# A change to a kernel

A Trainium2 kernel in Tile. Each change is traced through the code before it is run; then its result is given, and at the end why.

## The inputs

From the reference program:

~~~python
D_MODEL = 1024
BATCH = 1
SEQ = 256
DEPTH = 1
CHUNK = 64
Q_BLOCK = 128
MEM_LEN = 256
EPS = 1e-6
DA_HEADS = 4
DA_QK_DIM = D_MODEL // 16
DA_V_DIM = 2 * DA_QK_DIM
DA_QK_COLS = DA_HEADS * 2 * DA_QK_DIM
DA_WIDTH = DA_HEADS * DA_V_DIM
GLA_HEADS = 4
GLA_K_DIM = D_MODEL // 16
GLA_V_DIM = D_MODEL // 8
GLA_QK_COLS = GLA_HEADS * GLA_K_DIM
GLA_WIDTH = GLA_HEADS * GLA_V_DIM
GLA_GATE_RANK = 16
GLA_TAU = 16.0
MIX_WIDTH = DA_WIDTH + GLA_WIDTH
IN_WIDTH = 2 * DA_QK_COLS + DA_WIDTH + 2 * GLA_QK_COLS + 2 * GLA_WIDTH + GLA_GATE_RANK
CROSS_HEADS = 4
CROSS_DIM = D_MODEL // CROSS_HEADS
N_GROUPS = 4
EXPERTS_PER_GROUP = 8
N_EXPERTS = N_GROUPS * EXPERTS_PER_GROUP
TOP_K = 2
D_EXPERT = D_MODEL // 2
EXPERT_BLOCK = 128
HEAD_DIM = 64
MOBA_HEADS = 8
MOBA_BLOCK = 256
MOBA_TOPK = 3
MOBA_Q_CHUNK = 8
DSA_HEADS = 8
DSA_TOPK = 256
DSA_Q_CHUNK = 16
IDX_HEADS = 8
IDX_DIM = 64
X_HEADS = 4
X_HEAD_DIM = 128
ROPE_THETA = 10000.0
RMS_EPS = 1e-6
N_BRANCH = 3
NEG_INF = -jnp.inf
def setup_inputs(seed=0):
    out = dict(first_inputs(seed))
    for name, value in second_inputs(seed + 1).items():
        if name != "x":
            out[name + "_2"] = value
    return out
def setup_inputs(seed=0):
    import zlib
    import numpy as np
    out = dict(_drawn_inputs(seed))
    spreads = {}
    factors = {'da_q_norm': 3.73,
     'lambda_k2': 5.096,
     'da_out_norm': 2.812,
     'gla_gate_b': 3.104,
     'gla_out_norm': 3.799,
     'norm_cross': 8.0,
     'norm_mem': 8.0,
     'cross_q_norm': 8.0,
     'cross_k_norm': 6.621,
     'b_group': 8.0,
     'b_expert': 4.527,
     'g_in_2': 7.54,
     'b_merge_2': 8.0,
     'g_mem_2': 8.0,
     'g_final_2': 2.67}
    for name, (base, spread) in spreads.items():
        noise = np.random.default_rng([zlib.crc32(name.encode()), seed]).standard_normal(out[name].shape)
        drawn = base * np.exp(spread * noise) if base else spread * noise
        out[name] = __import__('jax').numpy.asarray(drawn.astype(out[name].dtype))
    for name, factor in factors.items():
        out[name] = (out[name] * factor).astype(out[name].dtype)
    return out
~~~

## The kernel

This version passes the check below. Parts that the changes do not touch are left out, as marked.

~~~python
from contextlib import ExitStack
import numpy as np
import concourse.bass as bass
import concourse.tile as tile
from concourse import mybir
from concourse._compat import with_exitstack
F32 = mybir.dt.float32
F32R = mybir.dt.float32r
BF = mybir.dt.bfloat16
I32 = mybir.dt.int32
U8 = mybir.dt.uint8
OP = mybir.AluOpType
AF = mybir.ActivationFunctionType
AX = mybir.AxisListType
P = 128
T = 256
D = 1024
PSUM = bass.MemoryType.PSUM
NEG = -1e30
LAM_INIT = 0.8 - 0.6
PRIO = 400
V_MIX, V_CROSS, V_MEM, V_FFN, V_IN2, V_MEM2, V_MERGE = 0, 8, 16, 24, 32, 40, 48
V_DAQ, V_DAK, V_DAO, V_GLAO, V_CQ, V_CK = 72, 73, 74, 75, 76, 78
NVEC = 80
C_ID, C_U, C_IOTA, C_ROW, C_ONE, C_COS, C_SIN, C_CAUS = 0, 128, 256, 320, 321, 449, 577, 705
NCST = 961
M_TRI, M_BLK, M_MSK, M_PAIR = 0, 384, 640, 896
NMX = 898
def shape_constants():
# ... lines 30 to 32 left out
    same = (i[:, None] // 64) == (i[None, :] // 64)
    L = (same & (i[:, None] <= i[None, :])).astype(np.float32)
# ... lines 35 to 55 left out
    m[:, M_MSK + 128:M_MSK + 256] = same & (i[None, :] < i[:, None])
    return c, m
@with_exitstack
def tile_layers(ctx: ExitStack, tc: tile.TileContext, A, out, dbg=None, upto=99):
    nc = tc.nc
    V, S, PE, G, SP = nc.vector, nc.scalar, nc.tensor, nc.gpsimd, nc.sync
    R1, R2, R3, UT, K2A, K2B = 5, 2, 2, 7, 27, 31
    REUSE = dict(reuse_waits="tile")
    const = ctx.enter_context(tc.tile_pool(name="const", bufs=1))
    small = ctx.enter_context(tc.tile_pool(name="small", bufs=4))
    ring1 = ctx.enter_context(tc.tile_pool(name="ring1", bufs=1))
    utp = ctx.enter_context(tc.tile_pool(name="utp", bufs=1))
    wspf = ctx.enter_context(tc.tile_pool(name="wspf", bufs=1))
    kvp = ctx.enter_context(tc.tile_pool(name="kvp", bufs=1))
    pmm = ctx.enter_context(tc.tile_pool(name="pmm", bufs=4, space=PSUM))
    psm = ctx.enter_context(tc.tile_pool(name="psm", bufs=4, space=PSUM))
    st = {"ring2": None, "ring3": None, "n": 0, "floor": 10 ** 9}
    ORDER = ["u"] * 3 + ["2"] * R2 + ["u"] * 2 + ["1"] * R1 + ["u"] * (UT - 5) + ["3"] * R3
    def unit(dt=F32):
        if st["ring2"] is None:
            return ring1.tile([P, 2048], dt, tag="w1", name="w1", bufs=R1)
        r = ORDER[st["n"] % len(ORDER)]
        st["n"] += 1
        if r == "3" and st["ring3"] is None:
            return unit(dt)
        if r == "u":
            return ut((P, 2048), dt)
        if r == "1":
            return ring1.tile([P, 2048], dt, tag="w1", name="w1", bufs=R1)
        if r == "2":
            return st["ring2"].tile([P, 2048], dt, tag="w2", name="w2", bufs=R2)
        return st["ring3"].tile([P, 2048], dt, tag="w3", name="w3", bufs=R3)
    def mmp(shape=(P, 512)):
        return pmm.tile(list(shape), F32, tag="mm", name="mm")
    def smp(shape=(P, 512)):
        return psm.tile(list(shape), F32, tag="sm", name="sm")
    def tiny(n, dt=F32):
        return small.tile([P, n], dt, tag=f"t{n}", name=f"t{n}", bufs=8)
    def k2(shape=(P, 512), dt=F32):
        return st["k2"].tile(list(shape), dt, tag="k2", name="k2")
    def ut(shape=(P, 2048), dt=F32, name="ut"):
        return utp.tile(list(shape), dt, tag="ut", name=name, bufs=UT)
    def kv():
        return kvp.tile([P, 512], F32, tag="kv", name="kv", bufs=4)
    def dump(name, ap):
        if dbg is not None and name in dbg:
            SP.dma_start(dbg[name], ap)
    def open_layer(n, k2n, wn):
        st["k2"] = tc.alloc_tile_pool(name="k2" + n, bufs=k2n, **REUSE)
        st["wsp"] = tc.alloc_tile_pool(name="wsp" + n, bufs=wn, **REUSE)
    def close_layer():
        for k in ("wsp", "k2"):
            st[k].release()
    h = const.tile([P, 2, D], F32, name="h")
    vec_r = const.tile([NVEC, P], F32, name="vec_r")
    cst = const.tile([P, NCST], F32, name="cst")
    for b in range(2):
        for tt in range(2):
            SP.dma_start(h[:, tt, b * 512:(b + 1) * 512], A["x"][tt * P:(tt + 1) * P, b * 512:(b + 1) * 512])
    S.dma_start(vec_r, A["vecs"])
    S.dma_start(cst[:, :P], A["cst"][:, :P])
    mx = tc.alloc_tile_pool(name="mx", bufs=1, **REUSE)
    open_layer("a", K2A, 2)
    cstm = mx.tile([P, NMX], F32, name="cstm")
    wgr = mx.tile([P, 128], F32, name="wgr")
    gwx = mx.tile([17, 256], F32, name="gwx")
    lamv = mx.tile([P, 4, 64], F32, name="lamv")
# ... lines 123 to 127 left out
    U = cst[:, C_U:C_U + P]
    vec = const.tile([P, NVEC], F32, name="vec")
# ... lines 130 to 132 left out
    hb = const.tile([P, 26], F32, name="hb")
# ... lines 134 to 136 left out
    junk_a = const.tile([P, 512], BF, name="junk_a")
    vecn = const.tile([P, 48], F32, name="vecn")
    V.tensor_scalar(vecn, vec[:, :48], -1.0 / 8192, None, op0=OP.mult)
    def col(i):
        return vecn[:, i:i + 1] if i < 48 else vec[:, i:i + 1]
    def rsqrt(ss, mul, n, eps=1e-6):
        x, y, q = tiny(n), tiny(n), tiny(n)
        V.tensor_scalar(x, ss, mul, eps, op0=OP.mult, op1=OP.add)
        G.tensor_scalar(y.bitcast(I32), x.bitcast(I32), -0.5, float(0x5f3759df), op0=OP.mult, op1=OP.add)
        for _ in range(3):
            G.tensor_tensor(q, y, y, op=OP.mult)
            G.tensor_tensor(q, q, x, op=OP.mult)
            G.tensor_scalar(q, q, -0.5, 1.5, op0=OP.mult, op1=OP.add)
            G.tensor_tensor(y, q, y, op=OP.mult)
        return y
    def rsqrt2(x):
        y, q = tiny(2), tiny(2)
        V.tensor_scalar(y.bitcast(I32), x.bitcast(I32), -0.5, float(0x5f3759df), op0=OP.mult, op1=OP.add)
        for f in (3.0, 12.0, 768.0):
            for c in range(2):
                s = slice(c, c + 1)
                V.scalar_tensor_tensor(q[:, s], y[:, s], y[:, s], x[:, s], op0=OP.mult, op1=OP.mult)
            for c in range(2):
                s = slice(c, c + 1)
                V.scalar_tensor_tensor(y[:, s], q[:, s], f, y[:, s], op0=OP.subtract, op1=OP.mult)
        return y
    def row_rs(src, junk):
        p, ss = tiny(4), tiny(2)
        for b in range(2):
            S.activation(junk(), src(0, b), AF.Square, scale=1 / 32, accum_out=p[:, 2 * b:2 * b + 1])
            V.scalar_tensor_tensor(junk(), src(1, b), 1 / 1024, src(1, b), op0=OP.mult, op1=OP.mult,
                                   accum_out=p[:, 2 * b + 1:2 * b + 2])
        V.scalar_tensor_tensor(ss, p[:, 0:2], 1e-6, p[:, 2:4], op0=OP.add, op1=OP.add)
        return rsqrt2(ss)
    def rows4(t=None):
        if t is not None:
            return lambda tt, b: t[:, tt, b * 512:(b + 1) * 512]
        ts = [[k2() for _ in range(2)] for _ in range(2)]
        return lambda tt, b: ts[tt][b]
    def load_rows(src):
        r = rows4()
        for tt in range(2):
            for b in range(2):
                SP.dma_start(r(tt, b), src[tt * P:(tt + 1) * P, b * 512:(b + 1) * 512])
        return r
    junk = lambda: junk_a
    hss = {}
    def residual(ps, blk):
        for tt in range(2):
            hs = h[:, tt, blk * 512:(blk + 1) * 512]
            V.tensor_tensor(hs, ps[tt], hs, op=OP.add)
        if blk == 0:
            hss["p"] = tiny(4)
        for tt in range(2):
            S.activation(junk_a[:, :512], h[:, tt, blk * 512:(blk + 1) * 512], AF.Square, scale=1 / 32,
                         accum_out=hss["p"][:, 2 * blk + tt:2 * blk + tt + 1])
    def h_rs():
        ss = tiny(2)
        V.scalar_tensor_tensor(ss, hss["p"][:, 0:2], 1e-6, hss["p"][:, 2:4], op0=OP.add, op1=OP.add)
        return rsqrt2(ss)
    def scaled(xn, src, rs):
        for b in range(2):
            st["last"] = [V.tensor_scalar(xn(0, b), src(0, b), rs[:, 0:1], None, op0=OP.mult),
                          S.activation(xn(1, b), src(1, b), AF.Copy, scale=rs[:, 1:2])]
        return xn
    def evac_split(hi, lo, ps, g=None):
        if g is None:
            S.activation(hi, ps, AF.Copy)
            V.tensor_tensor(lo, ps, hi.bitcast(F32), op=OP.subtract)
        else:
            S.activation(hi, ps, AF.Copy, scale=g)
            V.scalar_tensor_tensor(lo, ps, g, hi.bitcast(F32), op0=OP.mult, op1=OP.subtract)
    def ut_pair():
        return ut((P, 8, T), F32R, "uh"), ut((P, 8, T), F32R, "ul")
    def feature_major(xn, v0, pair=None):
        uh, ul = pair or ut_pair()
        for q in range(4):
            ps = smp((P, 2, T))
            for tt in range(2):
                for dd in range(2):
                    d = 2 * q + dd
                    PE.transpose(ps[:, dd, tt * P:(tt + 1) * P], xn(tt, d // 4)[:, d % 4 * P:(d % 4 + 1) * P], ident)
            for dd in range(2):
                d = 2 * q + dd
                evac_split(uh[:, d], ul[:, d], ps[:, dd], col(v0 + d))
        return uh, ul
    hsrc = rows4(h)
    def norm_rows():
        return scaled(rows4(), hsrc, h_rs())
    def norm_h(v0):
        return feature_major(norm_rows(), v0)
    def w_units(W, c0, n, k0, nd, dmas=1):
        us = []
        for k in range(k0, k0 + nd, 4):
            u = unit()
            v = u[:, :4 * n].rearrange("p (d n) -> p d n", d=4)
            c = 4 // dmas
            for i in range(0, 4, c):
                SP.dma_start(v[:, i:i + c], W[(k + i) * P:(k + i + c) * P, c0:c0 + n].rearrange("(d p) n -> p d n", p=P))
            us.append(v)
        return us
    def w_split(src, fill):
        d, n = src.shape[1:]
        if fill:
            wh = wspf.tile([P, d * n], F32R, tag="whf", name="whf", bufs=2)
            wl = wspf.tile([P, d * n], F32R, tag="wlf", name="wlf", bufs=2)
        else:
            wh = st["wsp"].tile([P, d * n], F32R, tag="whm", name="whm")
            wl = st["wsp"].tile([P, d * n], F32R, tag="wlm", name="wlm")
        wh = wh.rearrange("p (d n) -> p d n", d=d)
        wl = wl.rearrange("p (d n) -> p d n", d=d)
        with tc.high_priority(offset=0 if fill else max(0, min(PRIO, tc.cur_priority - st["floor"]))):
# ... lines 249 to 251 left out
    def gemm(uT, W, c0, n, form, fill=0, nd=8, ps=None, part=None, us=None):
        uh, ul = uT
        lo, cnt = part or (0, nd)
        nf = n // P if form == "B" else 0
        if ps is None:
            ps = [mmp((P, 2, T)) for _ in range(nf // 2)] if form == "B" else [mmp() for _ in range(2)]
        at = 0
        if us is None:
            us, at = w_units(W, c0, n, lo, cnt), lo
        step = 1 if fill else 2
        for k in range(0, cnt, step):
            wh, wl = w_split(us[(lo + k - at) // 4][:, (lo + k - at) % 4:(lo + k - at) % 4 + step], fill)
            ds_ = [lo + k + dd for dd in range(step)]
            if form == "A":
                for tt in range(2):
                    for dd, d in enumerate(ds_):
                        o, sl = ps[tt][:, :n], slice(tt * P, (tt + 1) * P)
                        PE.matmul(o, uh[:, d, sl], wh[:, dd], start=d == 0, stop=False)
                        PE.matmul(o, uh[:, d, sl], wl[:, dd], start=False, stop=False)
                        PE.matmul(o, ul[:, d, sl], wh[:, dd], start=False, stop=d == nd - 1)
            else:
                for dd, d in enumerate(ds_):
                    for f in range(nf):
                        o, sl = ps[f // 2][:, f % 2], slice(f * P, (f + 1) * P)
                        PE.matmul(o, wh[:, dd, sl], uh[:, d], start=d == 0 and f % 2 == 0, stop=False,
                                  skip_group_check=True)
                        PE.matmul(o, wh[:, dd, sl], ul[:, d], start=False, stop=False, skip_group_check=True)
                        PE.matmul(o, wl[:, dd, sl], uh[:, d], start=False, stop=d == nd - 1, skip_group_check=True)
        return ps
    class Filler:
        def __init__(self, uT, W, c0, form):
            self.a, self.form, self.ps, self.k = (uT, W, c0), form, None, 0
            self.us = w_units(W, c0, 512, 0, 8)
        def run(self, n=8):
            n = min(n, 8 - self.k)
            self.ps = gemm(*self.a, 512, self.form, fill=1, ps=self.ps, part=(self.k, n), us=self.us)
            self.k += n
    def gemm_res(uT, W):
        ps = [None, None]
        for half in range(2):
            for blk in range(2):
                ps[blk] = gemm(uT, W, blk * 512, 512, "A", ps=ps[blk], part=(4 * half, 4))
        for blk in range(2):
            residual(ps[blk], blk)
    W_IN = A["w_in"]
# ... lines 297 to 299 left out
    us = w_units(W_IN, 0, 512, 0, 8, 2)
    SP.dma_start(wgr, A["w_gr"])
    SP.dma_start(gwx, A["gwx"])
    SP.dma_start(cstm, A["cstm"])
    with tc.issue_after(st["last"][0].ins), tc.issue_after(st["last"][1].ins):
        dqps = gemm(u1, W_IN, 0, 512, "B", us=us)
    msk = mx.tile([P, 256], U8, name="msk")
# ... lines 307 to 313 left out
    grT = mx.tile([17, T], F32, name="grT")
# ... lines 315 to 317 left out
    for tt in range(2):
        PE.matmul(zps[:, tt], grT[:, tt * P:(tt + 1) * P], gwx, start=True, stop=True)
    z, az = k2((P, 2, 256)), k2((P, 2, 256))
    S.activation(z, zps, AF.Copy)
    V.scalar_tensor_tensor(az, z, -1.0, z, op0=OP.mult, op1=OP.max)
    S.activation(az, az, AF.Exp, scale=-1.0)
    S.activation(az, az, AF.Ln, bias=1.0)
    la = k2((P, 2, 256))
    V.scalar_tensor_tensor(la, z, 0.0, az, op0=OP.min, op1=OP.subtract)
# ... lines 327 to 331 left out
        V.tensor_scalar(dqT[f], dqps[f], col(V_DAQ), None, op0=OP.mult)
    dkps = gemm(u1, W_IN, 512, 512, "A")
    SP.dma_start(lamv, bass.AP(tensor=A["lam"].tensor, offset=A["lam"].offset, ap=[[0, P], [64, 4], [1, 64]]))
    rq_ps = smp((P, 2, 4, 2))
    for f in range(2):
        for hh in range(2):
            for tt in range(2):
                PE.matmul(rq_ps[:, tt, 2 * f + hh], sqq[f][:, hh, tt * P:(tt + 1) * P],
                          cstm[:, M_PAIR:M_PAIR + 2], start=True, stop=True)
    rq = rsqrt(rq_ps.rearrange("p a b c -> p (a b c)"), 1.0 / 64, 16)
    sc_q, ns_q = tiny(16), tiny(16)
    V.tensor_scalar(sc_q, rq, 0.125, None, op0=OP.mult)
# ... lines 344 to 346 left out
    for tt in range(2):
# ... lines 348 to 351 left out
    for tt in range(2):
        V.tensor_tensor(kn_[tt], dkps[tt].rearrange("p (a b) -> p a b", a=8),
                        rk[:, 8 * tt:8 * tt + 8, None].to_broadcast([P, 8, 64]), op=OP.mult)
    Ex = ut((P, 4, 2, T), name="Ex")
    for tt in range(2):
        for f in range(2):
            ps = smp((P, 3, P))
            PE.matmul(ps, la[:, tt, f * P:(f + 1) * P], tri, start=True, stop=True)
            S.activation(Ex[:, :3, f, tt * P:(tt + 1) * P], ps, AF.Exp)
            S.activation(Ex[:, 3, f, tt * P:(tt + 1) * P], ps[:, 0], AF.Exp, scale=-1.0)
    e_pos, e_run, e_end, e_neg = Ex[:, 0], Ex[:, 1], Ex[:, 2], Ex[:, 3]
    qps = gemm(u1, W_IN, 1536, 512, "B")
    SP.dma_start(cst[:, P:], A["cst"][:, P:])
    memx = load_rows(A["mem"])
    mT = []
    def mem_T():
        mT.extend(feature_major(scaled(memx, memx, row_rs(memx, junk)), V_MEM))
    kT = [kv().rearrange("p (a b) -> p a b", a=2) for _ in range(4)]
    vv = [[None] * 2 for _ in range(2)]
    mf = {}
    def mem_gemm(i, n=8):
        if i not in mf:
            mf[i] = Filler(mT, A["w_ckv"], i * 512, "A")
        mf[i].run(n)
    def mem_keys(blk):
        ps = mf[blk].ps
        ss4 = tiny(4)
        for tt in range(2):
# ... lines 380 to 384 left out
        for tt in range(2):
# ... lines 386 to 388 left out
        for hh in range(2):
# ... lines 390 to 394 left out
            for cc in range(2):
                S.activation(kT[2 * blk + hh][:, cc], pt[:, cc], AF.Copy, scale=col(V_CK + cc))
    def mem_values(blk):
        ps = mf[2 + blk].ps
        for tt in range(2):
            vv[tt][blk] = k2()
            S.activation(vv[tt][blk], ps[tt], AF.Copy)
    dkT = []
    for tt in range(2):
        ps = smp((P, 4, P))
        for hd in range(4):
            PE.transpose(ps[:, hd], kn_[tt][:, 2 * hd:2 * hd + 2].rearrange("p a b -> p (a b)"), ident)
        x = k2((P, 4, P))
        S.activation(x, ps, AF.Copy, scale=col(V_DAK))
        dkT.append(x)
    lt = mx.tile([P, 64], F32, name="lt")
    ld = tiny(2)
# ... lines 412 to 415 left out
    nlam = const.tile([P, 1], F32, name="nlam")
    V.scalar_tensor_tensor(nlam, le[:, 1:2], -LAM_INIT, le[:, 0:1], op0=OP.add, op1=OP.subtract)
    pTd, r8s, smt = [], [], []
    def diff_scores(tt):
# ... lines 420 to 423 left out
        for h0 in range(0, 4, nh):
            pss = [smp((P, nh, nk)) for _ in range(2)]
            for hh in range(nh):
                hd = h0 + hh
                for kt in range(tt + 1):
                    for s in range(2):
                        rs_ = slice(64 * s, 64 * s + 64)
                        PE.matmul(pss[s][:, hh, kt * P:(kt + 1) * P], dqT[hd // 2][rs_, hd % 2, tt * P:(tt + 1) * P],
                                  dkT[kt][rs_, hd], start=True, stop=True)
            for s in range(2):
                big = k2((P, nh, nk))
                for hh in range(nh):
                    hd = h0 + hh
                    V.tensor_tensor_reduce(big[:, hh], pss[s][:, hh], cstm[:, M_BLK + 256 - nk:M_BLK + 256], 1.0, -3e38,
                                           OP.add, OP.max, m8[:, 2 * hd + s:2 * hd + s + 1])
                    sm[hd][s] = big[:, hh]
# ... lines 440 to 455 left out
    def diff_pT(tt):
        pT = []
        for kt in range(tt + 1):
            ps = smp((P, 4, P))
            for hd in range(4):
                PE.transpose(ps[:, hd], smt[tt][hd][0][:, kt * P:(kt + 1) * P], ident)
            p = k2((P, 4, P))
            S.activation(p, ps, AF.Copy)
            pT.append(p)
        pTd.append(pT)
# ... lines 466 to 469 left out
        V.scalar_tensor_tensor(o, qps[0], 0.125, e, op0=OP.mult, op1=OP.mult)
    for o, e in ((kn, e_neg), (kp, e_pos), (kd, e_end)):
        V.tensor_tensor(o, qps[1], e, op=OP.mult)
    gv = [k2() for _ in range(2)]
    vps2 = gemm(u1, W_IN, 2048, 512, "A")
    for tt in range(2):
# ... lines 476 to 478 left out
    for tt in range(2):
        G.memset(aT[tt], 0.0)
        tsl = slice(tt * P, (tt + 1) * P)
        pss = [smp((P, 2, 2, P)) for _ in range(2)]
# ... lines 483 to 491 left out
    for tt in range(2):
        ps = smp((P, 2, P))
# ... lines 494 to 499 left out
    for tt in range(2):
# ... lines 501 to 505 left out
        ps = smp((P, 2, P))
# ... lines 507 to 522 left out
    for tt in range(2):
        o = k2((P, 4, P))
        pss = [smp((P, 2, P)) for _ in range(2)]
# ... lines 526 to 546 left out
    for tt in range(2):
        ps = smp((P, 4, P))
# ... lines 549 to 558 left out
    for tt in range(2):
        t = k2()
        S.activation(t, gps2[tt], AF.Tanh, scale=0.5)
        V.scalar_tensor_tensor(t, t, 1.0, gps2[tt], op0=OP.add, op1=OP.mult)
        gt.append(t)
    da = []
    for tt in range(2):
# ... lines 566 to 573 left out
    def cat(b, src, g, tt):
        ps = smp((P, 4, P))
        for hd in range(4):
            PE.transpose(ps[:, hd], src[:, hd], ident)
        sl = (slice(None), slice(4 * b, 4 * b + 4), slice(tt * P, (tt + 1) * P))
        evac_split(ch[sl], cl[sl], ps, g)
    ch, cl = ut_pair()
    for tt in range(2):
        cat(0, da[tt], hb[:, 24:25], tt)
    for tt in range(2):
# ... lines 584 to 587 left out
    for tt in range(2):
# ... lines 589 to 598 left out
    for blk in range(2):
        ps = gemm(uc, A["w_cq"], blk * 512, 512, "B")
        for f in range(2):
# ... lines 602 to 606 left out
            G.tensor_tensor(x[:, 0], x[:, 0], x[:, 1], op=OP.add)
            sq.append(x[:, 0])
    mem_gemm(2, 4)
    rq_ps = smp((P, 2, 4))
    for hd in range(4):
        for tt in range(2):
            PE.matmul(rq_ps[:, tt, hd:hd + 1], sq[hd][:, tt * P:(tt + 1) * P], ones[:, :1], start=True, stop=True)
    rq = rsqrt(rq_ps.rearrange("p a b -> p (a b)"), 1.0 / 256, 8)
    sc_q, ns_q = tiny(8), tiny(8)
# ... lines 616 to 620 left out
    for hp in range(2):
        for tt in range(2):
            m2, s2, nb, r2 = tiny(2), tiny(2), tiny(2), tiny(2)
            ps = smp((P, 2, T))
            for hh in range(2):
                hd = 2 * hp + hh
                for cc in range(2):
                    PE.matmul(ps[:, hh], qT[hd][:, cc, tt * P:(tt + 1) * P], kT[hd][:, cc], start=cc == 0, stop=cc == 1)
            V.tensor_reduce(m2, ps, axis=AX.X, op=OP.max)
            V.tensor_tensor(nb, m2, ns_q[:, 4 * tt + 2 * hp:4 * tt + 2 * hp + 2], op=OP.mult)
# ... lines 631 to 642 left out
    for hd in range(4):
        ps = smp((P, 2, T))
        for tt in range(2):
            for mt in range(2):
                PE.transpose(ps[:, mt, tt * P:(tt + 1) * P], pt_in[hd][tt][:, mt * P:(mt + 1) * P], ident)
        p = k2((P, 2, T))
        S.activation(p, ps, AF.Copy)
        ps = smp((P, 2, T))
        for dc in range(2):
# ... lines 652 to 655 left out
    gemm_res((oh, ol), A["w_co"])
    dump("h2", h)
    close_layer()
    mx.release()
    if upto <= 2:
        return
    xkT = [kv().rearrange("p (a b) -> p a b", a=2) for _ in range(2)]
    xv = [kv() for _ in range(2)]
    moeb = tc.alloc_tile_pool(name="moeb", bufs=1, **REUSE)
    st["ring2"] = tc.alloc_tile_pool(name="ring2", bufs=1, **REUSE)
    rt = tc.alloc_tile_pool(name="rt", bufs=1, **REUSE)
    def mt(shape, name, dt=F32):
        return moeb.tile([P] + list(shape), dt, name=name)
    def bc(ap, n):
        return ap[:, :, None].to_broadcast([P, 2, n])
    wrt = mt([288], "wrt")
    brt = mt([36], "brt")
    S.dma_start(wrt, A["w_rt"])
    S.dma_start(brt, bass.AP(tensor=A["b_rt"].tensor, offset=A["b_rt"].offset, ap=[[0, P], [1, 36]]))
    xnt = mt([2, D], "xn")
    scaled(rows4(xnt), hsrc, h_rs())
    xn4 = xnt.rearrange("p t (b f k) -> p t b k f", b=2, k=4)
    def xn(tt, d):
        return xn4[:, tt, d // 4, d % 4]
    def rows_T():
        xfT = rt.tile([P, 8, T], F32, tag="xfT", name="xfT")
        for q in range(4):
            ps = smp((P, 2, T))
            for tt in range(2):
                for dd in range(2):
                    d = 2 * q + dd
                    PE.transpose(ps[:, dd, tt * P:(tt + 1) * P], xn(tt, d), ident)
            S.activation(xfT[:, 2 * q], ps[:, 0], AF.Copy, scale=col(V_FFN + 2 * q))
            V.tensor_scalar(xfT[:, 2 * q + 1], ps[:, 1], col(V_FFN + 2 * q + 1), None, op0=OP.mult)
        return xfT
    xfT = rows_T()
    lg = mt([2, 40], "lg")
    G.memset(lg[:, :, 4:8], -3e38)
    vals, vale = mt([2, 8], "vals"), mt([2, 8], "vale")
    G.memset(vals, 3e38)
    G.memset(vale, 3e38)
    lps = smp((P, 2, 36))
    for d in range(8):
        for tt in range(2):
            PE.matmul(lps[:, tt], xfT[:, d, tt * P:(tt + 1) * P], wrt[:, d * 36:(d + 1) * 36], start=d + tt == 0,
                      stop=d == 7, skip_group_check=True)
    V.tensor_tensor(lg[:, :, :4], lps[:, :, :4], brt[:, None, :4].to_broadcast([P, 2, 4]), op=OP.add)
    V.tensor_tensor(lg[:, :, 8:], lps[:, :, 4:], brt[:, None, 4:].to_broadcast([P, 2, 32]), op=OP.add)
    pen, mle, ml2 = mt([2, 8], "pen"), mt([2, 32], "mle"), mt([2, 32], "ml2")
    V.tensor_reduce(vals[:, :, 0:1], lg[:, :, :4], axis=AX.X, op=OP.max)
    for tt in range(2):
        V.match_replace(pen[:, tt], vals[:, tt], lg[:, tt, :8], 1e37)
    V.tensor_scalar(pen, pen, 1e36, NEG, op0=OP.is_lt, op1=OP.mult)
# ... lines 709 to 711 left out
    for tt in range(2):
        V.max(top[:, tt], mle[:, tt])
    V.tensor_copy(vale[:, :, :2], top[:, :, :2])
    for tt in range(2):
        V.match_replace(ml2[:, tt], vale[:, tt], mle[:, tt], 1e37)
    M = mt([2, 32], "M")
    V.tensor_scalar(M, ml2, 1e36, None, op0=OP.is_gt)
    pps = smp((P, 2, 32))
    PE.matmul(pps[:, 0], U, M[:, 0], start=True, stop=True)
    PE.matmul(pps[:, 1], ones, M[:, 0], start=True, stop=False)
    PE.matmul(pps[:, 1], U, M[:, 1], start=False, stop=True)
    pos, over = mt([2, 32], "pos"), mt([2, 32], "over")
    V.scalar_tensor_tensor(pos, pps, 1.0, M, op0=OP.add, op1=OP.mult)
    sel = {}
    def gather(q, half):
        if half == 0:
            Dm = moeb.tile([P, 2, 4, 32], F32, tag="Dm", name="Dm", bufs=2)
# ... lines 729 to 731 left out
            sel[q] = (Dm, moeb.tile([P, 8, P], F32, tag="xg", name="xg", bufs=2))
        Dm, xg = sel[q]
        ps = smp((P, 4, P))
        for dd in range(4):
# ... lines 736 to 738 left out
        for dd in range(4):
            d = 4 * half + dd
            if dd % 2:
                S.activation(xg[:, d], ps[:, dd], AF.Copy, scale=col(V_FFN + d))
            else:
                V.tensor_scalar(xg[:, d], ps[:, dd], col(V_FFN + d), None, op0=OP.mult)
    gather(0, 0)
    eg, se, pg = mt([2, 4], "eg"), mt([2], "se"), mt([2], "pg")
    V.tensor_tensor(eg, lg[:, :, :4], vals[:, :, 0:1].to_broadcast([P, 2, 4]), op=OP.subtract)
    S.activation(eg, eg, AF.Exp)
    V.tensor_reduce(se, eg, axis=AX.X, op=OP.add)
# ... lines 750 to 752 left out
    V.tensor_tensor(gate, gate, M, op=OP.mult)
    V.tensor_reduce(den, gate, axis=AX.X, op=OP.add)
    V.tensor_tensor(den, den, se, op=OP.mult)
    V.reciprocal(pg, den)
    V.tensor_tensor(gate, gate, bc(pg, 32), op=OP.mult)
    V.tensor_scalar(over, pos, 32.5, None, op0=OP.is_gt)
    V.tensor_tensor(over, over, gate, op=OP.mult)
    cps = smp((P, 64))
    for tt in range(2):
        PE.matmul(cps[:32, 0:1], M[:, tt], ones[:, :1], start=tt == 0, stop=tt == 1)
    flag = moeb.tile([32, 1], F32, name="flag")
    V.tensor_scalar(flag, cps[:32, 0:1], 32.5, None, op0=OP.is_gt)
    cps = smp((P, 64))
    PE.matmul(cps[:32, 0:1], U[:32, :32], flag, start=True, stop=True)
    ohr = moeb.tile([32, 32], F32, name="ohr")
    V.tensor_scalar(ohr, iota[:32], cps[:32, 0:1], flag, op0=OP.is_equal, op1=OP.mult)
    cps = smp((P, 64))
    PE.matmul(cps[:1, :32], cst[:32, C_ROW:C_ROW + 1], ohr, start=True, stop=True)
    PE.matmul(cps[:1, 32:33], flag, ones[:32, :1], start=True, stop=True)
    lst = moeb.tile([1, 33], I32, name="lst")
    V.tensor_copy(lst, cps[:1, :33])
    loads, loaded = [], []
    def add_gu(q, k):
        def go(g, j):
            u = unit().rearrange("p (d n) -> p d n", d=4)
            SP.dma_start(u, A[g][4 * q + j, 4 * k * P:(4 * k + 4) * P, :].rearrange("(p d) n -> p d n", p=P))
            return [u]
        loads.extend([lambda g=g, j=j: go(g, j) for g in ("w_e_gate", "w_e_up") for j in range(4)])
    def add_dn(q, k, fine):
        W = A["w_e_down"]
        def go(j):
            u = unit().rearrange("p (c n) -> p c n", c=2)
            SP.dma_start(u, W[4 * q + j, 2 * k * P:2 * (k + 1) * P, :].rearrange("(p c) n -> p c n", p=P))
            return [u]
        def go_fine():
            us = [unit().rearrange("p (c n) -> p c n", c=2) for _ in range(4)]
            for cc in range(2):
                for b in range(2):
                    for j in range(4):
                        SP.dma_start(us[j][:, cc, b * 512:(b + 1) * 512],
                                     W[4 * q + j, 2 * k * P:2 * (k + 1) * P, b * 512:(b + 1) * 512]
                                     .rearrange("(p c) n -> p c n", p=P)[:, cc])
            return us
        loads.extend([go_fine] if fine else [lambda j=j: go(j) for j in range(4)])
    for q in range(8):
        for k in range(2):
            add_gu(q, k)
        for k in range(2):
            add_dn(q, k, fine=q == 7 and k == 1)
    def fetch(n):
        while len(loaded) < n:
            loaded.extend(loads.pop(0)())
    def weights(n):
        st["i"] += n
        fetch(st["i"])
        return loaded[st["i"] - n:st["i"]]
    st["i"] = 0
    fetch(R1 + R2 + UT)
    def silu_mul(o, gp, up, t):
        S.activation(t, gp, AF.Tanh, scale=0.5)
        V.scalar_tensor_tensor(t, t, 1.0, gp, op0=OP.add, op1=OP.mult)
        V.scalar_tensor_tensor(o, t, 0.5, up, op0=OP.mult, op1=OP.mult)
    def experts(q):
        Dm, xg = sel[q]
        gp, up = mmp(), mmp()
        for k in range(2):
            for g, ps in enumerate((gp, up)):
                us = weights(4)
                for dd in range(4):
                    d = 4 * k + dd
                    for j in range(4):
                        PE.matmul(ps[32 * j:32 * j + 32], xg[:, d, 32 * j:32 * j + 32], us[j][:, dd],
                                  start=d == 0, stop=d == 7, tile_position=(0, 32 * j))
                if q == 0 and k == g == 0:
                    gather(0, 1)
            if q < 7:
                gather(q + 1, k)
        t = wspf.tile([P, 512], F32, tag="whf", name="mt", bufs=2)
        silu_mul(t, gp, up, t)
        t4 = t.rearrange("p (k f c) -> p k c f", k=2, c=2)
        ps = smp((P, 4, P))
        for c in range(4):
            PE.transpose(ps[:, c], t4[:, c // 2, c % 2], ident)
        hT = moeb.tile([P, 4, P], F32, tag="hT", name="hT", bufs=2)
        S.activation(hT, ps, AF.Copy)
        V.tensor_tensor(Dm, Dm, gate[:, :, 4 * q:4 * q + 4, None].to_broadcast([P, 2, 4, 32]), op=OP.mult)
        ps = smp((P, 2, P))
        for tt in range(2):
            PE.transpose(ps[:, tt], Dm[:, tt].rearrange("p e s -> p (e s)"), ident)
        DT = moeb.tile([P, 2, P], F32, tag="DT", name="DT", bufs=2)
        V.tensor_copy(DT, ps)
        dn = [mmp(), mmp()]
        for k in range(2):
            us = weights(4)
            for cc in range(2):
                c = 2 * k + cc
                for b in range(2):
                    for j in range(4):
                        PE.matmul(dn[b][32 * j:32 * j + 32], hT[:, c, 32 * j:32 * j + 32],
                                  us[j][:, cc, b * 512:(b + 1) * 512], start=c == 0, stop=c == 3, tile_position=(0, 32 * j))
        o = moeb.tile([P, D], F32, tag="eo", name="eo", bufs=1)
        S.activation(o[:, :512], dn[0], AF.Copy)
        S.activation(o[:, 512:768], dn[1][:, :256], AF.Copy)
        V.tensor_copy(o[:, 768:], dn[1][:, 256:])
        for b in range(2):
            ps = []
            for tt in range(2):
                ps.append(smp())
                PE.matmul(ps[tt], DT[:, tt], o[:, b * 512:(b + 1) * 512], start=True, stop=True)
            if q == 7:
                residual(ps, b)
            else:
                for tt in range(2):
                    hs = h[:, tt, b * 512:(b + 1) * 512]
                    V.tensor_tensor(hs, ps[tt], hs, op=OP.add)
    def overflow():
        n_over = nc.values_load(lst[0:1, 32:33], min_val=0, max_val=15)
        with tc.For_i(0, n_over, 1) as i:
            e = nc.values_load(lst[0:1, bass.ds(i, 1)], min_val=0, max_val=31)
            xfT = rows_T()
            gc = mt([2], "gc")
            V.tensor_copy(gc, over[:, :, bass.ds(e, 1)].rearrange("p a b -> p (a b)"))
            pss = [[mmp((P, 2, T)) for _ in range(2)] for _ in range(2)]
            for g, W in enumerate((A["w_e_gate"], A["w_e_up"])):
                for k in range(4):
                    u = rt.tile([P, 2, 512], F32, tag="ow", name="ow", bufs=2)
                    SP.dma_start(u, W[bass.ds(e, 1), (k // 2) * 512:(k // 2) * 512 + 512, :]
                                 .rearrange("o (p d) n -> p (o d) n", p=P)[:, k % 2 * 2:k % 2 * 2 + 2])
                    for dd in range(2):
                        d = 2 * k + dd
                        for c in range(4):
                            PE.matmul(pss[g][c // 2][:, c % 2], u[:, dd, c * P:(c + 1) * P], xfT[:, d],
                                      start=d == 0 and c % 2 == 0, stop=d == 7, skip_group_check=True)
            hd_ = moeb.tile([P, 4, T], F32, tag="eo", name="eo", bufs=1)
            for f in range(2):
                x = hd_[:, 2 * f:2 * f + 2]
                silu_mul(x, pss[0][f], pss[1][f], x)
            dn = [[mmp() for _ in range(2)] for _ in range(2)]
            for c in range(4):
                u = rt.tile([P, 2, 512], F32, tag="ow", name="ow", bufs=2)
                SP.dma_start(u, A["w_e_down"][bass.ds(e, 1), c * P:(c + 1) * P, :].rearrange("o p (b n) -> p (o b) n", b=2))
                for tt in range(2):
                    for b in range(2):
                        PE.matmul(dn[tt][b], hd_[:, c, tt * P:(tt + 1) * P], u[:, b], start=c == 0, stop=c == 3)
            for tt in range(2):
                for b in range(2):
                    hs = h[:, tt, b * 512:(b + 1) * 512]
                    V.scalar_tensor_tensor(hs, dn[tt][b], gc[:, tt:tt + 1], hs, op0=OP.mult, op1=OP.add)
    m2 = {}
    def mem2_in():
        t = ut((P, 2, D))
        for tt in range(2):
            SP.dma_start(t[:, tt], A["mem_2"][tt * P:(tt + 1) * P])
        m2["x"] = rows4(t)
    def mem2_T():
        m2["T"] = feature_major(scaled(m2["x"], m2["x"], row_rs(m2["x"], junk)), V_MEM2)
    def mem2_k():
        ps = gemm(m2["T"], A["w_mem_kv_2"], 0, 512, "B", fill=1)
        for f in range(2):
            S.activation(xkT[f], ps[f], AF.Copy)
    def mem2_v():
        ps = gemm(m2["T"], A["w_mem_kv_2"], 512, 512, "A", fill=1)
        for tt in range(2):
            S.activation(xv[tt], ps[tt], AF.Copy)
    for q in range(8):
        experts(q)
        if 1 < q < 6:
            (mem2_in, mem2_T, mem2_k, mem2_v)[q - 2]()
        if q == 0:
            fetch(st["i"] + R1 + R2 + UT)
            overflow()
            rt.release()
            st["ring3"] = tc.alloc_tile_pool(name="ring3", bufs=1, **REUSE)
    dump("h3", h)
    for k in ("ring3", "ring2"):
        st[k].release()
    st["ring2"] = None
    moeb.release()
    if upto <= 3:
        return
    open_layer("b", K2B, 2)
    W2 = A["w_in_2"]
    u2 = norm_h(V_IN2)
    def rope(o, ps, tt):
        n = ps.shape[1]
        cos = cst[:, None, C_COS + 64 * tt:C_COS + 64 * tt + 64].to_broadcast([P, n, 64])
        sin = cst[:, None, C_SIN + 64 * tt:C_SIN + 64 * tt + 64].to_broadcast([P, n, 64])
        a, b = k2((P, n, 64)), k2((P, n, 64))
        V.tensor_tensor(a, ps, cos, op=OP.mult)
        V.tensor_tensor(b, ps, sin, op=OP.mult)
        V.tensor_tensor(o[:, :, :32], a[:, :, :32], b[:, :, 32:], op=OP.add)
        V.tensor_tensor(o[:, :, 32:], a[:, :, 32:], b[:, :, :32], op=OP.add)
    def heads(ps):
        return ps.rearrange("p (a b) -> p a b", b=64)
    def roped_T(c0):
        ps = gemm(u2, W2, c0, 512, "A")
        r = []
        for tt in range(2):
            o = k2((P, 8, 64))
            rope(o, heads(ps[tt]), tt)
            r.append(pairs_T(o))
        return r
    def pairs_T(o):
        pt = smp((P, 4, P))
        for p in range(4):
            PE.transpose(pt[:, p], o[:, 2 * p:2 * p + 2].rearrange("p a b -> p (a b)"), ident)
        x = k2((P, 4, P))
        S.activation(x, pt, AF.Copy)
        return x
    ps0 = gemm(u2, W2, 4096, 320, "A")
# ... lines 963 to 965 left out
    for tt in range(2):
# ... lines 967 to 972 left out
        V.tensor_scalar(w, ps1[tt][:, 256:264], float(8.0 ** -0.5), 0.125, op0=OP.mult, op1=OP.mult)
        wq.append(w)
        iqT.append(pairs_T(o))
        pt = smp((P, P))
        PE.transpose(pt, ik2.rearrange("p a b -> p (a b)"), ident)
# ... lines 978 to 980 left out
    for tt in range(2):
        nk = (tt + 1) * P
        acc = accs[tt]
        for p0 in range(0, 4, 4 // (tt + 1)):
            n = 4 // (tt + 1)
            pss = [smp((P, n, nk)) for _ in range(2)]
            for p in range(n):
                for r in range(2):
                    rs_ = slice(64 * r, 64 * r + 64)
                    PE.matmul(pss[r][:, p], iqT[tt][rs_, p0 + p], ikT[rs_, :nk], start=True, stop=True)
            for r in range(2):
                rl = k2((P, n, nk))
                S.activation(rl, pss[r], AF.Relu)
                for p in range(n):
                    g = 2 * (p0 + p) + r
# ... lines 996 to 1000 left out
    def top64(tt, n):
        for _ in range(n):
            t8 = tiny(8)
            V.max(t8, accs[tt])
            V.match_replace(accs[tt], t8, accs[tt], -3e38)
    def top_mask(tt):
        nk = (tt + 1) * P
        V.tensor_scalar(dmask[tt], accs[tt], -2e38, NEG, op0=OP.is_ge, op1=OP.mult)
        V.tensor_tensor(dmask[tt], dmask[tt], cst[:, C_CAUS + 256 - nk:C_CAUS + 256], op=OP.min)
    def gate_T(c0):
        ps = gemm(u2, W2, c0, 512, "B")
        r = []
        for f in range(2):
            t = k2((P, 2, T))
            S.activation(t, ps[f], AF.Tanh, scale=0.5)
            V.scalar_tensor_tensor(t, t, 1.0, ps[f], op0=OP.add, op1=OP.mult)
            r.append(t)
        return r
    def split4(ps2, sg):
        yh = [k2((P, 2, T), F32R) for _ in range(2)]
        yl = [k2((P, 2, T), F32R) for _ in range(2)]
        for f in range(2):
            y = k2((P, 2, T))
            V.scalar_tensor_tensor(y, ps2[f], 0.5, sg[f], op0=OP.mult, op1=OP.mult)
            S.activation(yh[f], y, AF.Copy)
            V.tensor_tensor(yl[f], y, yh[f].bitcast(F32), op=OP.subtract)
        return yh, yl
    class Chunks:
        def __init__(self, ts):
            self.ts = ts
        def __getitem__(self, ix):
            p, d = ix[0], ix[1]
            return self.ts[d // 2][(p, d % 2) + tuple(ix[2:])]
    def attend(qT, kT, v, masks):
        pT = [[None] * 2 for _ in range(2)]
        for tt in range(2):
# ... lines 1037 to 1081 left out
    def plain(c0):
        ps = gemm(u2, W2, c0, 512, "A")
        r = []
        for tt in range(2):
            x = k2()
            S.activation(x, ps[tt], AF.Copy)
            r.append(x)
        return r
# ... lines 1090 to 1120 left out
    for tt in range(2):
# ... lines 1122 to 1126 left out
    ps = gemm(u2, W2, 4680, 512, "B")
# ... lines 1128 to 1132 left out
    for tt in range(2):
# ... lines 1134 to 1152 left out
        ps = smp((P, 2, T))
        for tt in range(2):
# ... lines 1155 to 1177 left out
    S.dma_start(gfin, bass.AP(tensor=A["g_final"].tensor, offset=A["g_final"].offset, ap=[[0, P], [1, D]]))
    hg = [k2() for _ in range(2)]
    for tt in range(2):
# ... lines 1181 to 1183 left out
    for tt in range(2):
        S.activation(hg[tt], hg[tt], AF.Copy, scale=rs[:, tt:tt + 1])
# ... lines 1186 to 1214 left out
_INS = ("x", "mem", "mem_2", "vecs", "cst", "cstm", "lam", "gwx", "w_gr", "w_rt", "b_rt", "g_final",
        "w_in", "w_o", "w_cq", "w_ckv", "w_co", "w_e_gate", "w_e_up", "w_e_down", "w_in_2", "w_mem_kv_2",
        "w_up_moba_2", "w_up_dsa_2", "w_up_cross_2", "w_out_2")
def kernel(**inputs):
    import concourse.bacc as bacc
    from concourse.bass_utils import run_bass_kernel_spmd
    arrays = pack(inputs)
    nc = bacc.Bacc("TRN2", target_bir_lowering=False, num_devices=1)
    A = {k: nc.dram_tensor(k, arrays[k].shape, mybir.dt.from_np(arrays[k].dtype), kind="ExternalInput").ap()
         for k in _INS}
    out = nc.dram_tensor("out", (T, D), F32, kind="ExternalOutput").ap()
    with tile.TileContext(nc) as tc:
        tile_layers(tc, A, out)
    r = run_bass_kernel_spmd(nc, [{k: arrays[k] for k in _INS}], core_ids=[0])
    return r.results[0]["out"].reshape(1, T, D)
~~~

## The check

Each version is built for the chip and then run in the instruction-level simulator with its race detector on. The run must end, and the outputs must be finite and agree with the reference within bounds. A version can fail by a data race, a semaphore race, a deadlock, NaN or inf, wrong values, a read of memory that it has not written, or a refusal by the build. The simulator fills memory that was never written with NaN and refuses most reads of bytes that still belong to an earlier tile. Tile gives a tile its slot at its first write; tiles of one tag take their slots in the order in which the code first writes them, while other ready work may be reordered; a deadlock over slots is found when the kernel is built. The race detector takes semaphore waits and drains, with what follows from them, as order. Queue order serves between TensorE's matmuls and transposes, except in the row-tile case below; on another engine it does not order a compute instruction's write after an earlier compute instruction's read, whatever the distance. It also counts as data races, when nothing orders them, two engines on one PSUM bank and 32-partition quadrant, reads included; two matmuls from different row tiles of one tiling mode into one bank and quadrant; and two Pool instructions in which different Q7 cores both read or both write the same 16 partitions, the cores being counted from each operand's start partition. A wait on an engine's compute instruction covers its earlier compute instructions. Most reads of SBUF or PSUM bytes last written under another tensor's name are refused, padding included.

## Change 1, to the kernel above

~~~diff
--- before.py
+++ after.py
@@ -59,32 +59,27 @@
 def tile_layers(ctx: ExitStack, tc: tile.TileContext, A, out, dbg=None, upto=99):
     nc = tc.nc
     V, S, PE, G, SP = nc.vector, nc.scalar, nc.tensor, nc.gpsimd, nc.sync
-    R1, R2, R3, UT, K2A, K2B = 5, 2, 2, 7, 27, 31
+    R1, R2, UT, K2A, K2B = 5, 6, 8, 27, 31
     REUSE = dict(reuse_waits="tile")
     const = ctx.enter_context(tc.tile_pool(name="const", bufs=1))
     small = ctx.enter_context(tc.tile_pool(name="small", bufs=4))
     ring1 = ctx.enter_context(tc.tile_pool(name="ring1", bufs=1))
     utp = ctx.enter_context(tc.tile_pool(name="utp", bufs=1))
     wspf = ctx.enter_context(tc.tile_pool(name="wspf", bufs=1))
-    kvp = ctx.enter_context(tc.tile_pool(name="kvp", bufs=1))
     pmm = ctx.enter_context(tc.tile_pool(name="pmm", bufs=4, space=PSUM))
     psm = ctx.enter_context(tc.tile_pool(name="psm", bufs=4, space=PSUM))
-    st = {"ring2": None, "ring3": None, "n": 0, "floor": 10 ** 9}
-    ORDER = ["u"] * 3 + ["2"] * R2 + ["u"] * 2 + ["1"] * R1 + ["u"] * (UT - 5) + ["3"] * R3
+    st = {"ring2": None, "n": 0, "floor": 10 ** 9}
+    ORDER = ["u"] * 5 + ["1"] * R1 + ["u"] * (UT - 5) + ["2"] * R2
     def unit(dt=F32):
         if st["ring2"] is None:
             return ring1.tile([P, 2048], dt, tag="w1", name="w1", bufs=R1)
         r = ORDER[st["n"] % len(ORDER)]
         st["n"] += 1
-        if r == "3" and st["ring3"] is None:
-            return unit(dt)
         if r == "u":
             return ut((P, 2048), dt)
         if r == "1":
             return ring1.tile([P, 2048], dt, tag="w1", name="w1", bufs=R1)
-        if r == "2":
-            return st["ring2"].tile([P, 2048], dt, tag="w2", name="w2", bufs=R2)
-        return st["ring3"].tile([P, 2048], dt, tag="w3", name="w3", bufs=R3)
+        return st["ring2"].tile([P, 2048], dt, tag="w2", name="w2", bufs=R2)
     def mmp(shape=(P, 512)):
         return pmm.tile(list(shape), F32, tag="mm", name="mm")
     def smp(shape=(P, 512)):
@@ -95,8 +90,6 @@
         return st["k2"].tile(list(shape), dt, tag="k2", name="k2")
     def ut(shape=(P, 2048), dt=F32, name="ut"):
         return utp.tile(list(shape), dt, tag="ut", name=name, bufs=UT)
-    def kv():
-        return kvp.tile([P, 512], F32, tag="kv", name="kv", bufs=4)
     def dump(name, ap):
         if dbg is not None and name in dbg:
             SP.dma_start(dbg[name], ap)
@@ -366,7 +359,8 @@
     mT = []
     def mem_T():
         mT.extend(feature_major(scaled(memx, memx, row_rs(memx, junk)), V_MEM))
-    kT = [kv().rearrange("p (a b) -> p a b", a=2) for _ in range(4)]
+    kTs = ut((P, 4, 2, T), name="kT")
+    kT = [kTs[:, i] for i in range(4)]
     vv = [[None] * 2 for _ in range(2)]
     mf = {}
     def mem_gemm(i, n=8):
@@ -659,11 +653,8 @@
     mx.release()
     if upto <= 2:
         return
-    xkT = [kv().rearrange("p (a b) -> p a b", a=2) for _ in range(2)]
-    xv = [kv() for _ in range(2)]
     moeb = tc.alloc_tile_pool(name="moeb", bufs=1, **REUSE)
     st["ring2"] = tc.alloc_tile_pool(name="ring2", bufs=1, **REUSE)
-    rt = tc.alloc_tile_pool(name="rt", bufs=1, **REUSE)
     def mt(shape, name, dt=F32):
         return moeb.tile([P] + list(shape), dt, name=name)
     def bc(ap, n):
@@ -677,8 +668,7 @@
     xn4 = xnt.rearrange("p t (b f k) -> p t b k f", b=2, k=4)
     def xn(tt, d):
         return xn4[:, tt, d // 4, d % 4]
-    def rows_T():
-        xfT = rt.tile([P, 8, T], F32, tag="xfT", name="xfT")
+    def rows_T(xfT):
         for q in range(4):
             ps = smp((P, 2, T))
             for tt in range(2):
@@ -687,8 +677,8 @@
                     PE.transpose(ps[:, dd, tt * P:(tt + 1) * P], xn(tt, d), ident)
             S.activation(xfT[:, 2 * q], ps[:, 0], AF.Copy, scale=col(V_FFN + 2 * q))
             V.tensor_scalar(xfT[:, 2 * q + 1], ps[:, 1], col(V_FFN + 2 * q + 1), None, op0=OP.mult)
-        return xfT
-    xfT = rows_T()
+    xfT = ut((P, 8, T), name="xfT")
+    rows_T(xfT)
     lg = mt([2, 40], "lg")
     G.memset(lg[:, :, 4:8], -3e38)
     vals, vale = mt([2, 8], "vals"), mt([2, 8], "vale")
@@ -807,7 +797,7 @@
         fetch(st["i"])
         return loaded[st["i"] - n:st["i"]]
     st["i"] = 0
-    fetch(R1 + R2 + UT)
+    fetch(len(ORDER))
     def silu_mul(o, gp, up, t):
         S.activation(t, gp, AF.Tanh, scale=0.5)
         V.scalar_tensor_tensor(t, t, 1.0, gp, op0=OP.add, op1=OP.mult)
@@ -833,7 +823,7 @@
         ps = smp((P, 4, P))
         for c in range(4):
             PE.transpose(ps[:, c], t4[:, c // 2, c % 2], ident)
-        hT = moeb.tile([P, 4, P], F32, tag="hT", name="hT", bufs=2)
+        hT = moeb.tile([P, 4, P], F32, tag="hT", name="hT", bufs=1)
         S.activation(hT, ps, AF.Copy)
         V.tensor_tensor(Dm, Dm, gate[:, :, 4 * q:4 * q + 4, None].to_broadcast([P, 2, 4, 32]), op=OP.mult)
         ps = smp((P, 2, P))
@@ -850,15 +840,15 @@
                     for j in range(4):
                         PE.matmul(dn[b][32 * j:32 * j + 32], hT[:, c, 32 * j:32 * j + 32],
                                   us[j][:, cc, b * 512:(b + 1) * 512], start=c == 0, stop=c == 3, tile_position=(0, 32 * j))
-        o = moeb.tile([P, D], F32, tag="eo", name="eo", bufs=1)
-        S.activation(o[:, :512], dn[0], AF.Copy)
-        S.activation(o[:, 512:768], dn[1][:, :256], AF.Copy)
-        V.tensor_copy(o[:, 768:], dn[1][:, 256:])
+        o = [wspf.tile([P, 512], F32, tag="wlf", name="eo", bufs=2) for _ in range(2)]
+        S.activation(o[0], dn[0], AF.Copy)
+        S.activation(o[1][:, :256], dn[1][:, :256], AF.Copy)
+        V.tensor_copy(o[1][:, 256:], dn[1][:, 256:])
         for b in range(2):
             ps = []
             for tt in range(2):
                 ps.append(smp())
-                PE.matmul(ps[tt], DT[:, tt], o[:, b * 512:(b + 1) * 512], start=True, stop=True)
+                PE.matmul(ps[tt], DT[:, tt], o[b], start=True, stop=True)
             if q == 7:
                 residual(ps, b)
             else:
@@ -866,34 +856,35 @@
                     hs = h[:, tt, b * 512:(b + 1) * 512]
                     V.tensor_tensor(hs, ps[tt], hs, op=OP.add)
     def overflow():
+        xfT = ut((P, 8, T), name="xfo")
+        ow = moeb.tile([P, 2, 512], F32, tag="xg", name="ow", bufs=2)
+        hd_ = [wspf.tile([P, 2, T], F32, tag="wlf", name="eo", bufs=2) for _ in range(2)]
+        for t in [xfT, ow] + hd_:
+            G.memset(t[:, 0, :1], 0.0)
         n_over = nc.values_load(lst[0:1, 32:33], min_val=0, max_val=15)
         with tc.For_i(0, n_over, 1) as i:
             e = nc.values_load(lst[0:1, bass.ds(i, 1)], min_val=0, max_val=31)
-            xfT = rows_T()
+            rows_T(xfT)
             gc = mt([2], "gc")
             V.tensor_copy(gc, over[:, :, bass.ds(e, 1)].rearrange("p a b -> p (a b)"))
             pss = [[mmp((P, 2, T)) for _ in range(2)] for _ in range(2)]
             for g, W in enumerate((A["w_e_gate"], A["w_e_up"])):
                 for k in range(4):
-                    u = rt.tile([P, 2, 512], F32, tag="ow", name="ow", bufs=2)
-                    SP.dma_start(u, W[bass.ds(e, 1), (k // 2) * 512:(k // 2) * 512 + 512, :]
+                    SP.dma_start(ow, W[bass.ds(e, 1), (k // 2) * 512:(k // 2) * 512 + 512, :]
                                  .rearrange("o (p d) n -> p (o d) n", p=P)[:, k % 2 * 2:k % 2 * 2 + 2])
                     for dd in range(2):
                         d = 2 * k + dd
                         for c in range(4):
-                            PE.matmul(pss[g][c // 2][:, c % 2], u[:, dd, c * P:(c + 1) * P], xfT[:, d],
+                            PE.matmul(pss[g][c // 2][:, c % 2], ow[:, dd, c * P:(c + 1) * P], xfT[:, d],
                                       start=d == 0 and c % 2 == 0, stop=d == 7, skip_group_check=True)
-            hd_ = moeb.tile([P, 4, T], F32, tag="eo", name="eo", bufs=1)
             for f in range(2):
-                x = hd_[:, 2 * f:2 * f + 2]
-                silu_mul(x, pss[0][f], pss[1][f], x)
+                silu_mul(hd_[f], pss[0][f], pss[1][f], hd_[f])
             dn = [[mmp() for _ in range(2)] for _ in range(2)]
             for c in range(4):
-                u = rt.tile([P, 2, 512], F32, tag="ow", name="ow", bufs=2)
-                SP.dma_start(u, A["w_e_down"][bass.ds(e, 1), c * P:(c + 1) * P, :].rearrange("o p (b n) -> p (o b) n", b=2))
+                SP.dma_start(ow, A["w_e_down"][bass.ds(e, 1), c * P:(c + 1) * P, :].rearrange("o p (b n) -> p (o b) n", b=2))
                 for tt in range(2):
                     for b in range(2):
-                        PE.matmul(dn[tt][b], hd_[:, c, tt * P:(tt + 1) * P], u[:, b], start=c == 0, stop=c == 3)
+                        PE.matmul(dn[tt][b], hd_[c // 2][:, c % 2, tt * P:(tt + 1) * P], ow[:, b], start=c == 0, stop=c == 3)
             for tt in range(2):
                 for b in range(2):
                     hs = h[:, tt, b * 512:(b + 1) * 512]
@@ -906,26 +897,27 @@
         m2["x"] = rows4(t)
     def mem2_T():
         m2["T"] = feature_major(scaled(m2["x"], m2["x"], row_rs(m2["x"], junk)), V_MEM2)
+    xkv = []
     def mem2_k():
+        xkv.append(ut((P, 4, 512), name="xkv"))
         ps = gemm(m2["T"], A["w_mem_kv_2"], 0, 512, "B", fill=1)
         for f in range(2):
-            S.activation(xkT[f], ps[f], AF.Copy)
+            S.activation(xkv[0][:, f], ps[f].rearrange("p a b -> p (a b)"), AF.Copy)
     def mem2_v():
         ps = gemm(m2["T"], A["w_mem_kv_2"], 512, 512, "A", fill=1)
         for tt in range(2):
-            S.activation(xv[tt], ps[tt], AF.Copy)
+            S.activation(xkv[0][:, 2 + tt], ps[tt], AF.Copy)
     for q in range(8):
         experts(q)
         if 1 < q < 6:
             (mem2_in, mem2_T, mem2_k, mem2_v)[q - 2]()
         if q == 0:
-            fetch(st["i"] + R1 + R2 + UT)
+            fetch(st["i"] + len(ORDER) - 1)
             overflow()
-            rt.release()
-            st["ring3"] = tc.alloc_tile_pool(name="ring3", bufs=1, **REUSE)
     dump("h3", h)
-    for k in ("ring3", "ring2"):
-        st[k].release()
+    xkT = [xkv[0][:, f].rearrange("p (a b) -> p a b", a=2) for f in range(2)]
+    xv = [xkv[0][:, 2 + tt] for tt in range(2)]
+    st["ring2"].release()
     st["ring2"] = None
     moeb.release()
     if upto <= 3:
~~~

### Trace

1. Hunks in order.
- Constants: R2 goes 2→6, UT 7→8; `kvp` and `ring3` are removed; `ORDER` becomes u×5, 1×5, u×3, 2×6 (length 19).
- `kv()` is removed; `kT` becomes four views of one `ut` tile `kTs`, (P,4,2,256).
- `rt` is removed; `rows_T` takes its destination; the router `xfT` is a `ut` tile.
- The first prefetch is `fetch(len(ORDER))`.
- `hT` goes to bufs=1; `o` becomes two [P,512] tiles of tag `wlf`.
- `overflow`: `xfo` (tag `ut`), `ow` (tag `xg`) and two `hd_` (tag `wlf`) are made before the loop, each with a Pool memset; one `ow` serves all twelve DMAs.
- `xkv`, one `ut` tile (P,4,512), replaces `xkT`/`xv`; the second prefetch is `st["i"] + 18`.

2. First prefetch: does it fit the slots? Units 0..18 take 8 `ut`, 5 `w1` and 6 `w2`, which equal UT, R1 and R2. The router `xfT` also holds a `ut` slot. Its last readers are the `lps` matmuls, which come before the fetch in the code. The eighth `ut` load (unit 12) waits for that release on SP. The router's own loads are `S.dma_start(wrt, ...)` and `S.dma_start(brt, ...)`, off the SP queue, so no cycle forms. `kTs` has its last printed read in the cross scores, before `gemm_res((oh, ol), ...)`.

3. Second prefetch: is a `ut` slot left for `xfo`? `experts(0)` takes 4×4 gate/up units and 2×4 down units, so `st["i"]` = 24. `fetch(42)` loads units 24..41. Modulo 19 these are positions 5..18 and 0..3.
- `w1`: positions 5..9, 5 of 5.
- `w2`: positions 13..18, 6 of 6.
- `ut`: positions 10..12 and 0..3, 7 of 8.
Position 4, a "u", is the one omitted. `xfo` is the eighth `ut` tile, first written by its memset after those DMAs in code order. The slots needed come from units 0..23, all read inside `experts(0)`. The `- 1` in `fetch(st["i"] + len(ORDER) - 1)` makes the count exact.

4. `ow` on tag `xg`, bufs=2. Both shapes are 4096 B. After `experts(0)`, `xg` of q=0 has had its last read at d=7 of `up`, and `xg` of q=1 is written and waits for `experts(1)`. `ow` takes the freed slot: 2 of 2. `gather(2, 0)` needs a slot in `experts(1)`, after the loop has finished with `ow`. The body of `gather` is partly left out.

5. Tag `wlf`, bufs=2, 2048 B each (fill uses step 1, n=512). `o[0]` and `o[1]` fill both slots and are last read by `PE.matmul(ps[tt], DT[:, tt], o[b], ...)`. The two `hd_` memsets then take both slots until the loop ends. `mem2_k` and `mem2_v` split weights between `experts` calls, when no `o` is live. `t` sits on `whf`, a separate tag. The live count never exceeds 2.

6. Later `ut` pressure. From unit 42 on, loads are on demand, at most four at a time.
- q=2→3: `t` of `mem2_in` plus 4 units = 5.
- `mem2_T`: `t`, `uh`, `ul` = 3.
- `mem2_k`: `uh`, `ul`, two units, then `xkv` = at most 5. `xkv` gets its slot at the activation after the gemm, so the early `tile()` call reserves nothing.
- q=5: `uh`, `ul`, `xkv` plus 4 units = 7 of 8.
- q=7 with `go_fine`: `xkv` plus 4 = 5.
In layer 2 `xkv` holds one slot and seven remain, and in layer 1 `kTs` does likewise, so the added slot pays for the added tile. The other `ut` users of both layers are partly left out.

7. SBUF space. Fixed pools: `utp` grows 8192 B and `kvp` gives back 4×2048 = 8192 B, so layers 1 and 2 are unchanged. In the expert phase `ring2` grows 32768, `rt` goes (−16384), `eo` goes (−4096) and `hT` shrinks (−2048): net +10240 B. `ring2` is 49152 B. `moeb`, each tile rounded to 32 B: wrt 1152, brt 160, xn 8192, lg 320, vals/vale/pen/top 256, mle/ml2/M/pos/over/gate 1536, Dm 2048, xg 8192, eg/se/pg/den/flag/gc 192, ohr 128, lst 160, hT 2048, DT 2048 = 26432 B. The phase needs 75584 B. Layer 2 places `k2b` (31×2048 = 63488) and `wspb` (4×4096 = 16384), 79872 B, in the same room. That leaves 4288 B.

8. Reads of new names.
- `xfo`: `rows_T` writes chunks 2q and 2q+1 for q=0..3, all eight, before the matmuls read `xfT[:, d]`.
- `ow`: each DMA writes the whole [P,2,512] tile before it is read.
- `hd_[f]`: `S.activation(t, gp, AF.Tanh, ...)` writes all of it first. `hd_[c // 2][:, c % 2]` gives c=0→(0,0), c=2→(1,0), c=3→(1,1), matching `pss[g][c // 2][:, c % 2]`.
- `o[1]`: columns 0..255 and 256..511 are both written.
- `xkv`: rows 0,1 come from `mem2_k` and rows 2,3 from `mem2_v`; the views give (P,2,256) and (P,512), the old shapes. Their readers are left out.
- `kTs[:, i][:, cc]` is written for i = 2·blk+hh and cc = 0,1.
No printed read touches a byte under an old name.

9. The single `ow`: can DMA k+1 overwrite what PE still reads? Trip k=0 loads `ow` and eight matmuls read it; k=1 rewrites the same tile, and so on to the last down load at c=3. These are write-after-read pairs on one tile, which Tile tracks from the tile's access history and guards with semaphores. Between iterations the default back edge drains and barriers all engines. The cost is lost overlap, and the values are the same.

10. The four memsets. All targets are SBUF, which Pool may write; each is 128 partitions × one fp32, starting at partition 0, so each core writes its own 16 partitions in every one. They hit four different tiles and read nothing. Inside the loop ScalarE, a DMA and ScalarE again overwrite those words: write-after-write on the same tile, recorded by Tile across the loop entry. With `n_over` = 0 the tiles are never read and are released after the loop.

11. Remaining places. `hT` with one buffer: the copy for q+1 waits on the down matmuls of q, which precede it in code and depend on nothing later. ScalarE and VectorE both read the bank of `dn[1]`; Tile serializes two engines on one bank of a tensor, which meets the rule of the Trainium skill, "PSUM — Partial Sum Buffer", that two engines must not share a bank and quadrant at once. `ps[f].rearrange("p a b -> p (a b)")` merges 2×256 contiguous fp32, one bank. The removed `rt.release()` and `ring3` carried only waits for their own memory, which is no longer handed over.

12. Weighing. No certain fault turns up. The tightest counts are 8 of 8 on `ut` and 2 of 2 on `xg` and `wlf` at the loop, and each is met. Space fits with about 4 KiB to spare. The riskiest new access is the `xfo` memset taking the last `ut` slot before the loop, closed by `fetch(st["i"] + len(ORDER) - 1)`; next comes the ordering of the memsets against the writes inside `For_i`. The version is expected to pass.

Verdict before the run: it passes the check (chance of passing: 78 in 100).

### Result

The version passed the check.

## Why change 1 passed

A near version deadlocked:

~~~text
DeadlockException: Deadlock detected!
Tile Dm_3323 (needed by I-3324, InstTensorTensor from kernel.py::721) is waiting for a slot of tag 'Dm' (without tag= or offset=, a tile's tag is its name) of pool 'moeb' (bufs=2); all of that tag's slots are held by Dm_2726, Dm_3131.
Tile ow_2977 (needed by I-2916, BassTileLoopBlock from kernel.py::861) is waiting for a slot of tag 'xg' of pool 'moeb' (bufs=2); only 1 of that tag's slots is held (by xg_2729), but this control-flow block can't start until as many are free as its body uses.
[cut]
~~~

From that version to this one (the hunks that bear on the fault; 2 others are left out):

~~~diff
--- before.py
+++ after.py
@@ -858,8 +857,13 @@
                     V.tensor_tensor(hs, ps[tt], hs, op=OP.add)
     def overflow():
+        xfT = ut((P, 8, T), name="xfo")
+        ow = moeb.tile([P, 2, 512], F32, tag="xg", name="ow", bufs=2)
+        hd_ = [wspf.tile([P, 2, T], F32, tag="wlf", name="eo", bufs=2) for _ in range(2)]
+        for t in [xfT, ow] + hd_:
+            G.memset(t[:, 0, :1], 0.0)
         n_over = nc.values_load(lst[0:1, 32:33], min_val=0, max_val=15)
         with tc.For_i(0, n_over, 1) as i:
             e = nc.values_load(lst[0:1, bass.ds(i, 1)], min_val=0, max_val=31)
-            xfT = rows_T()
+            rows_T(xfT)
             gc = mt([2], "gc")
             V.tensor_copy(gc, over[:, :, bass.ds(e, 1)].rearrange("p a b -> p (a b)"))
@@ -867,22 +871,19 @@
             for g, W in enumerate((A["w_e_gate"], A["w_e_up"])):
                 for k in range(4):
-                    u = moeb.tile([P, 2, 512], F32, tag="xg", name="ow", bufs=2)
-                    SP.dma_start(u, W[bass.ds(e, 1), (k // 2) * 512:(k // 2) * 512 + 512, :]
+                    SP.dma_start(ow, W[bass.ds(e, 1), (k // 2) * 512:(k // 2) * 512 + 512, :]
                                  .rearrange("o (p d) n -> p (o d) n", p=P)[:, k % 2 * 2:k % 2 * 2 + 2])
                     for dd in range(2):
                         d = 2 * k + dd
                         for c in range(4):
-                            PE.matmul(pss[g][c // 2][:, c % 2], u[:, dd, c * P:(c + 1) * P], xfT[:, d],
+                            PE.matmul(pss[g][c // 2][:, c % 2], ow[:, dd, c * P:(c + 1) * P], xfT[:, d],
                                       start=d == 0 and c % 2 == 0, stop=d == 7, skip_group_check=True)
-            hd_ = [wspf.tile([P, 2, T], F32, tag="wlf", name="eo", bufs=2) for _ in range(2)]
             for f in range(2):
                 silu_mul(hd_[f], pss[0][f], pss[1][f], hd_[f])
             dn = [[mmp() for _ in range(2)] for _ in range(2)]
             for c in range(4):
-                u = moeb.tile([P, 2, 512], F32, tag="xg", name="ow", bufs=2)
-                SP.dma_start(u, A["w_e_down"][bass.ds(e, 1), c * P:(c + 1) * P, :].rearrange("o p (b n) -> p (o b) n", b=2))
+                SP.dma_start(ow, A["w_e_down"][bass.ds(e, 1), c * P:(c + 1) * P, :].rearrange("o p (b n) -> p (o b) n", b=2))
                 for tt in range(2):
                     for b in range(2):
-                        PE.matmul(dn[tt][b], hd_[c // 2][:, c % 2, tt * P:(tt + 1) * P], u[:, b], start=c == 0, stop=c == 3)
+                        PE.matmul(dn[tt][b], hd_[c // 2][:, c % 2, tt * P:(tt + 1) * P], ow[:, b], start=c == 0, stop=c == 3)
             for tt in range(2):
                 for b in range(2):
~~~

The tightest place is the slot count at `overflow()`. After `experts(0)`, one of the two slots of tag `xg` holds the gathered rows for q=1, and only `experts(1)`, coded after the loop, reads them.

The near version called `moeb.tile([P, 2, 512], F32, tag="xg", name="ow", bufs=2)` inside `For_i`, 2×4 + 4 = 12 times a trip. The rule comes from the message: the block "can't start until as many are free as its body uses". With `xg_2729` held (likely the q=1 rows) only one slot was free, so `ow_2977` waited on work likely placed after the loop; the `Dm_3323` wait is likely downstream. The message is cut.

This version makes one `ow` before the loop, and `G.memset(t[:, 0, :1], 0.0)` is its first write, so it takes the single free slot and the body allocates nothing on `xg`. `xfo` and both `hd_` are handled alike; `fetch(st["i"] + len(ORDER) - 1)` leaves `xfo` the eighth `ut` slot (that fetch without the `- 1`: not run). The earlier kernel was safe because `ow` had its own tag in pool `rt`. The pass settles nothing about the chip.

The trace in hindsight. Step 4 decided it: `ow` takes the freed `xg` slot, 2 of 2, with step 3's count (units 24..41: 5 `w1`, 6 `w2`, 7 `ut`) recounted as stated. The trace did not state the block-entry rule that the near version broke (one `ow` made inside the body, without hoist or memset: not run), and step 12 ranked `ut` above `xg`, the tag the near version's message names. Steps 4, 6 and 8 rested on left-out lines (`gather`, other `ut` users, readers of `xkT`/`xv`); step 7 guessed the sizes of left-out router tiles and used layer 2's 79872 B as the room. The pass settles space and those slot counts.

To carry over. When tiles used inside a `For_i` body move onto a tag shared with code outside it, count all the slots held across the loop against the slots the body allocates (at most `bufs`); by the message, the block can't start until as many are free as its body uses. A tile made and first written before the loop and used inside it takes its slot before the block starts, and holds it through the loop.
